# A change to a kernel

A Trainium2 kernel in Tile for eight cores. Each change is traced through the code before it is run; then its result is given, and at the end why.

## The inputs

From the reference program:

~~~python
D_MODEL = 1024
BATCH = 1
SEQ = 512
DEPTH = 1
GLA_HEADS = 4
GLA_DK = 128
GLA_DV = 256
GLA_GATE_RANK = 16
GLA_TAU = 16.0
GLA_CHUNK = 64
NSA_HEADS = 8
NSA_GROUPS = 2
NSA_REP = NSA_HEADS // NSA_GROUPS
NSA_DH = 64
NSA_CMP_LEN = 32
NSA_CMP_STRIDE = 16
NSA_SLC_LEN = 64
NSA_N_SEL = 16
NSA_WINDOW = 512
NSA_Q_BLOCK = 128
D_FF = 2816
RMS_EPS = 1e-6
NEG = -1e30
GLA_QK_W = GLA_HEADS * GLA_DK
GLA_V_W = GLA_HEADS * GLA_DV
NSA_Q_W = NSA_HEADS * NSA_DH
NSA_KV_W = NSA_GROUPS * NSA_DH
NSA_GATE_W = NSA_HEADS * 3
IN_SPLITS = (GLA_QK_W, GLA_QK_W, GLA_V_W, GLA_V_W, GLA_GATE_RANK,
             NSA_Q_W, NSA_KV_W, NSA_KV_W, NSA_KV_W, NSA_KV_W, NSA_KV_W, NSA_KV_W,
             NSA_GATE_W, D_MODEL, D_MODEL)
IN_WIDTH = 4 * GLA_QK_W // 2 + 2 * GLA_V_W + GLA_GATE_RANK + NSA_Q_W + 6 * NSA_KV_W + NSA_GATE_W + 2 * D_MODEL
kernel_name = 'gla_nsa_hybrid_block'
_drawn_inputs = setup_float32
def setup_float32(seed: int = 0) -> dict:
    key = jax.random.key(0)
    ks = jax.random.split(key, 24)
    f32 = jnp.float32
    def normal(k, shape, fan_in):
        return jax.random.normal(k, shape, f32) * (fan_in ** -0.5)
    def gain(k, shape):
        return 1.0 + 0.1 * jax.random.normal(k, shape, f32)
    Ld = DEPTH
    return {
        'x': jax.random.normal(ks[0], (BATCH, SEQ, D_MODEL), f32),
        'norm_mix_pre': gain(ks[1], (Ld, D_MODEL)),
        'norm_mix_post': gain(ks[2], (Ld, D_MODEL)),
        'norm_ffn_pre': gain(ks[3], (Ld, D_MODEL)),
        'norm_ffn_post': gain(ks[4], (Ld, D_MODEL)),
        'w_in': normal(ks[5], (Ld, D_MODEL, IN_WIDTH), D_MODEL),
        'gla_w_alpha2': normal(ks[6], (Ld, GLA_GATE_RANK, GLA_QK_W), GLA_GATE_RANK),
        'gla_b_alpha': 0.1 * jax.random.normal(ks[7], (Ld, GLA_QK_W), f32),
        'gla_norm_g': gain(ks[8], (Ld, GLA_DV)),
        'nsa_cmp_pe_k': 0.1 * jax.random.normal(ks[9], (Ld, NSA_CMP_LEN, NSA_DH), f32),
        'nsa_cmp_w1_k': normal(ks[10], (Ld, NSA_CMP_LEN * NSA_DH, NSA_DH), NSA_CMP_LEN * NSA_DH),
        'nsa_cmp_w2_k': normal(ks[11], (Ld, NSA_DH, NSA_DH), NSA_DH),
        'nsa_cmp_pe_v': 0.1 * jax.random.normal(ks[12], (Ld, NSA_CMP_LEN, NSA_DH), f32),
        'nsa_cmp_w1_v': normal(ks[13], (Ld, NSA_CMP_LEN * NSA_DH, NSA_DH), NSA_CMP_LEN * NSA_DH),
        'nsa_cmp_w2_v': normal(ks[14], (Ld, NSA_DH, NSA_DH), NSA_DH),
        'w_proj_gla': normal(ks[15], (Ld, GLA_V_W, D_MODEL), GLA_V_W),
        'w_proj_nsa': normal(ks[16], (Ld, NSA_Q_W, D_MODEL), NSA_Q_W),
        'w_out': normal(ks[17], (Ld, D_MODEL, D_MODEL), D_MODEL),
        'w_ffn_gate': normal(ks[18], (Ld, D_MODEL, D_FF), D_MODEL),
        'w_ffn_up': normal(ks[19], (Ld, D_MODEL, D_FF), D_MODEL),
        'w_ffn_down': normal(ks[20], (Ld, D_FF, D_MODEL), D_FF),
    }
def setup_float32(seed=0):
    import zlib
    import numpy as np
    out = dict(_drawn_inputs(seed))
    spreads = {}
    factors = {'nsa_cmp_pe_k': 8.0}
    for name, (base, spread) in spreads.items():
        noise = np.random.default_rng([zlib.crc32(name.encode()), seed]).standard_normal(out[name].shape)
        drawn = base * np.exp(spread * noise) if base else spread * noise
        out[name] = jnp.asarray(drawn.astype(out[name].dtype))
    for name, factor in factors.items():
        out[name] = (out[name] * factor).astype(out[name].dtype)
    return out
def setup_inputs():
    return {k: jnp.asarray(v).astype(jnp.bfloat16) for k, v in setup_float32(0).items()}
~~~

## The kernel

This version passes the check below. Parts that the changes do not touch are left out, as marked.

~~~python
import ml_dtypes
import numpy as np
from concourse import mybir
import concourse.bass as bass
from concourse.masks import make_identity
AX = ("core_a", "core_b", "hbm")
BF = mybir.dt.bfloat16
F32 = mybir.dt.float32
ACTF = mybir.ActivationFunctionType
ALU = mybir.AluOpType
GROUPS = [list(range(8))]
def input_shard_spec():
    col = (None, None, AX)
    return {
        "x": (None, AX, None),
        "w_ffn_gate": col,
        "w_ffn_up": col,
        "w_proj_gla": col,
        "w_proj_nsa": col,
        "nsa_cmp_w1_k": (None, AX, None),
        "nsa_cmp_w1_v": (None, AX, None),
    }
def kernel(tc, ins, outs):
# ... lines 24 to 56 left out
    ENG = mybir.EngineType
    with contextlib.ExitStack() as st:
        P = st.enter_context(tc.sbuf_pool(name="p", bufs=1))
        PS = st.enter_context(tc.psum_pool(name="ps", bufs=8))
        def ps(shape, dtype=F32, name="bank"):
            return PS.tile(shape, dtype, name=name, tag="bank")
        TF = st.enter_context(tc.sbuf_pool(name="tf", bufs=8))
        E8 = st.enter_context(tc.sbuf_pool(name="e8", bufs=3))
        TB = st.enter_context(tc.sbuf_pool(name="tbp", bufs=4))
        W16 = st.enter_context(tc.sbuf_pool(name="w16", bufs=4))
        SM = st.enter_context(tc.sbuf_pool(name="smp", bufs=7))
        def sb(shape, dtype, name):
            return P.tile(shape, dtype, name=name)
        def tf(shape, dtype, name):
            return TF.tile(shape, dtype, name=name, tag="tf")
        def tb(shape, dtype, name):
            return TB.tile(shape, dtype, name=name, tag="tb")
        def e8(shape, dtype, name):
            return E8.tile(shape, dtype, name=name, tag="e8")
        def w16(shape, dtype, name):
            return W16.tile(shape, dtype, name=name, tag="w16")
        st.enter_context(tc.manual_schedule(engines={ENG.PE, ENG.DVE, ENG.Activation, ENG.SP, ENG.Pool}))
        DEP = mybir.DependencyInfo(mybir.DependencyClass.Sync, mybir.DependencyReason.DATA)
        issued = []
        def load(out, in_, depth=5, after=None):
            d = nc.sync.dma_start(out=out, in_=in_)
            if len(issued) >= depth:
                tc.add_manual_dep(d.ins, issued[-depth].ins.name, DEP, reason="bounded load queue")
            if after is not None:
                tc.add_manual_dep(d.ins, after.ins.name, DEP, reason="load behind an exchange")
            issued.append(d)
            return d
        def exchange(dst, src, **kw):
            with tc.collective(replica_groups=GROUPS, shared_outs=[dst], sems=1) as cc:
                (r,) = cc.sems
                inc = cc.remote_dma_broadcast_einops(dst, src, remote_sem=r, **kw)
                cc.wait_inc(r, inc, acquire=[dst])
        rbs = w16([128, 1320 + 8 * 180 + 512], BF, "rbs")
        x2 = rbs[:, 2760:3272]
# ... lines 96 to 100 left out
        xo = sb([128, 2, 256], BF, "xo")
# ... lines 102 to 154 left out
        cc0 = first.enter_context(tc.collective(replica_groups=GROUPS, shared_outs=[*[hT[:, j] for j in range(4)], wra[:], wrk[:], w1all[:], kvall[:]], sems=8))
        def send(cc, i, dst, src, **kw):
            inc = cc.remote_dma_broadcast_einops(dst, src, remote_sem=cc.sems[i], **kw)
            cc.wait_inc(cc.sems[i], inc, acquire=[dst])
        idle = sb([128, 512], BF, "idle")
        nc.vector.memset(idle[:].bitcast(mybir.dt.int32), 0)
        def warm(n, cols_=512):
            wb = ps([128, 512], F32, "warm")
            for _ in range(n):
                nc.tensor.matmul(wb[:, 0:cols_], lhsT=idle[:, 0:128], rhs=idle[:, 0:cols_], start=True, stop=True)
        KO = (0, 4, 1, 5, 2, 6, 3, 7)
# ... lines 166 to 197 left out
        def hk(n):
            return hT[:, n // 2, n % 2].rearrange("p r t -> p (r t)")
# ... lines 200 to 222 left out
        q2 = [sb([67, 512], BF, f"q2{b}") for b in range(2)]
        nc.gpsimd.memset(q1[64:67], 1.0)
        nc.gpsimd.memset(q1[64:65], 0.0)
        for b in range(2):
            nc.gpsimd.memset(q2[b][64:67], 1.0)
        nc.gpsimd.memset(kca[0:64], 0.0)
        rstm = sb([128, 8, 64], BF, "rstm")
        nc.gpsimd.memset(rstm[:], 1.0)
        nc.gpsimd.memset(rstm[:, :, 0:1], 0.0)
        vaug = sb([128, 4, 2, 65], BF, "vaug")
        nc.gpsimd.memset(vaug[:, :, :, 64:65], 1.0)
        attn = sb([128, 512], BF, "attn")
        nc.gpsimd.memset(attn[:].bitcast(mybir.dt.int32), 0)
        vcbd = sb([128, 4, 65], BF, "vcbd")
        nc.gpsimd.memset(vcbd[:], 0.0)
        for i in range(4):
            nc.gpsimd.memset(vcbd[32 * i:32 * i + 32, i, 64:65], 1.0)
        hs = sb([128, 32], BF, "hs")
        nc.gpsimd.memset(hs[:], 0.0)
        ppid = nc.gpsimd.partition_id()
        pgrp4 = (ppid // 4) * 4
        def projT(w, m, name, out=None, ks=range(8)):
            out = ps([m, 512], F32, name) if out is None else out
            for n in ks:
                nc.tensor.matmul(out[:], lhsT=w(KO[n]), rhs=hk(n), start=(n == 0), stop=(n == 7))
            return out
        nm = [sb([128, 4], BF, f"nm{b}") for b in range(2)]
        def maxrow(b):
            pm = ps([128, 512], F32, "pm")
            for i in range(4):
                nc.tensor.matmul(pm[64:65, 128 * i:128 * i + 128], lhsT=nm[b][:, i:i + 1], rhs=ident[:], start=True, stop=True)
            nc.scalar.copy(out=q2[b][64:65, :], in_=pm[64:65, :])
        v_sb = sb([128, 4, 128], BF, "v_sb")
        ge = sb([128, 4, 3], F32, "ge")
        def ptok(i, copy=nc.vector.tensor_copy):
            tok = slice(128 * i, 128 * i + 128)
            pt = ps([128, 131], F32, "pt")
            for n in range(8):
                nc.tensor.matmul(pt[:], lhsT=hk(n)[:, tok], rhs=wtok[:, KO[n], 0:131], start=(n == 0), stop=(n == 7))
            copy(out=v_sb[:, i], in_=pt[:, 0:128])
            nc.scalar.activation(out=ge[:, i], in_=pt[:, 128:131], func=ACTF.Exp, scale=-1.0)
        def pass2(b, mid=None, late=None):
            m = None
            pts = []
            ta, tb_, tc_ = [ps([128, 512], F32, "s2") for _ in range(3)]
            s2s = [ta[:, 0:512], tb_[:, 0:384], tc_[:, 0:256], tb_[:, 384:512]]
            for j in (0, 1, 3, 2):
                n = 512 - 128 * j
                nc.tensor.matmul(s2s[j], lhsT=kaug[b][:, 128 * j:128 * j + 128], rhs=q2[b][:, 128 * j:512], start=True, stop=False, skip_group_check=True)
                nc.tensor.matmul(s2s[j][:, 0:128], lhsT=ident[:], rhs=msk[:, 1, :], start=False, stop=True, skip_group_check=True)
                if j == 0 and mid:
                    m = mid()
            for j in range(4):
                pj = sb([128, 512 - 128 * j], BF, f"P{b}{j}")
                nc.scalar.activation(out=pj[:], in_=s2s[j], func=ACTF.Exp)
                if j == 0 and late:
                    late()
                pts.append(pj)
            return pts, m
        O = [None] * 3
        osum = [sb([128, 4, 64], F32, f"osum{b}") for b in range(3)]
        obf = sb([128, 4, 64], BF, "obf")
        def pv(b, pts):
            O[1 + b] = ps([128, 4, 65], F32, f"O{1 + b}")
            for i in range(4):
                for j in range(i + 1):
                    nc.tensor.matmul(O[1 + b][:, i], lhsT=pts[j][:, 128 * (i - j):128 * (i - j) + 128], rhs=vaug[:, j, b], start=(j == 0), stop=(j == i))
        ge1 = sb([128, 4, 3], F32, "ge1")
        dens = [sb([128, 4], F32, f"den{b}") for b in range(3)]
        def den(b):
            nc.vector.scalar_tensor_tensor(out=dens[b][:], in0=O[b][:, :, 64], scalar=1e-30, in1=ge1[:, :, b], op0=ALU.max, op1=ALU.mult)
        def inv(b):
            nc.vector.reciprocal(out=dens[b][:], in_=dens[b][:])
        def weigh(b):
            nc.vector.tensor_tensor(out=osum[b][:], in0=O[b][:, :, 0:64], in1=dens[b][:].unsqueeze(2).to_broadcast([128, 4, 64]), op=ALU.mult)
        def sigm(out, src, name):
            e = tf([128, 512], F32, name + "_e")
            nc.scalar.activation(out=e[:], in_=src, func=ACTF.Exp, scale=-1.0)
            nc.scalar.activation(out=e[:], in_=e[:], func=ACTF.Ln, bias=1.0)
            nc.scalar.activation(out=out, in_=e[:], func=ACTF.Exp, scale=-1.0)
        SHIFT = 1.0 / 16
        t = {}
        def mm8(out, lhs, rhs):
            for n in range(8):
                nc.tensor.matmul(out, lhsT=lhs(KO[n], n), rhs=rhs(KO[n], n), start=(n == 0), stop=(n == 7))
        def act(out, in_, func, **kw):
            nc.scalar.activation(out=out, in_=in_, func=func, **kw)
        pk = projT(lambda k: wk[:, k], 128, "pk")
        cps2 = ps([128, 18], BF, "cps2")
        nc.tensor.transpose(cps2[:], colrows[:], ident[0:18, 0:18])
# ... lines 313 to 316 left out
        nc.vector.tensor_copy(out=kvc0[:, 496:512], in_=ppe[:, 0:16])
        pnq = projT(lambda k: wra[:, k, 0:80], 80, "pnq")
        aT = tb([80, 512], BF, "aT")
        nc.vector.tensor_copy(out=aT[64:80], in_=pnq[64:80])
# ... lines 321 to 368 left out
        wo = w16([128, 8, 1024], BF, "wo")
        def load_wo(lo, hi, after=None):
            for i in range(lo, hi):
                load(wo[:, i], ins["w_out"][0].rearrange("(k p) c -> p k c", p=128)[:, i], after=after if i == lo else None)
        load_wo(0, 3)
        gpm = sb([128, 256], BF, "gpm")
        gpf = sb([128, 256], BF, "gpf")
        wfg = sb([128, 8, 384], BF, "wfg")
        wfu = sb([128, 8, 352], BF, "wfu")
        ffnv = {n_: ins[n_][0].rearrange("(k p) c -> p k c", p=128) for n_ in ("w_ffn_gate", "w_ffn_up")}
        def load_ffn(lo, hi, after=None):
            for i in range(lo, hi):
                load(wfg[:, 2 * i:2 * i + 2, 0:352], ins["w_ffn_gate"][0].rearrange("(k p) c -> p k c", p=128)[:, 2 * i:2 * i + 2], after=after if i == lo else None)
                load(wfu[:, 2 * i:2 * i + 2], ins["w_ffn_up"][0].rearrange("(k p) c -> p k c", p=128)[:, 2 * i:2 * i + 2])
        FT = ((0, 128), (128, 128), (256, 96))
        wd = [w16([128, 8, 1024], BF, f"wd{j}") for j in range(3)]
        wdv = ins["w_ffn_down"][0].rearrange("(r f) c -> f r c", f=352)
        def load_gain(t_, nm_):
            for q in range(4):
                nc.sync.dma_start(out=t_[32 * q:32 * q + 32, :], in_=ins[nm_][0:1, 256 * q:256 * q + 256].to_broadcast([32, 256]))
        def load_down(j, after=None, rs=range(8)):
            f0, fn = FT[j]
            for i in rs:
                load(wd[j][0:fn, i], wdv[f0:f0 + fn, i], after=after if i == rs[0] else None)
# ... lines 393 to 395 left out
        act(eb[:], bcum[:], ACTF.Exp, scale=SHIFT)
        pq = projT(lambda k: wq[:, k], 128, "pq")
        ke = sb([128, 512], BF, "ke")
        nc.vector.tensor_mul(out=ke[:], in0=pk[:], in1=enb[:])
        nc.vector.tensor_scalar(out=ge1[:], in0=ge[:], scalar1=1.0, scalar2=None, op0=ALU.add)
        qe = sb([128, 512], BF, "qe")
        nc.vector.scalar_tensor_tensor(out=qe[:], in0=pq[:], scalar=128.0 ** -0.5, in1=eb[:], op0=ALU.mult, op1=ALU.mult)
        def group_keys():
            for b in range(2):
                for hf in range(2):
                    nc.vector.tensor_copy(out=kaug[b][0:64, 256 * hf:256 * hf + 256], in_=kvall[64 * hf:64 * hf + 64, bass.ds(vgrp4 + b, 1), 0:256].rearrange("p o c -> p (o c)"))
        def group_cmp():
            for u_ in range(2):
                for hf in range(2):
                    nc.gpsimd.tensor_copy(out=kvc[64 * u_:64 * u_ + 64, 256 * hf:256 * hf + 256], in_=kvall[64 * hf:64 * hf + 64, bass.ds(pgrp4 + 2 + u_, 1), 0:256].rearrange("p o c -> p (o c)"))
            nc.gpsimd.tensor_copy(out=kvc0[:, 0:496], in_=kvc[:, 0:496])
        def group_values():
            for b in range(2):
                nc.gpsimd.tensor_copy(out=vaug[:, :, b, 0:64].rearrange("p i (e c) -> p e i c", e=2), in_=kvall[:, bass.ds(pgrp4 + 2 * b, 2), 256:384].rearrange("p e (i c) -> p e i c", i=4))
        def s1mm(b, mid=None):
            ta, tb_, tc_ = [ps([128, 512], F32, "s1") for _ in range(3)]
            t["s1", b] = [ta[:, 384:512], tb_[:, 0:256], ta[:, 0:384], tc_[:, 0:512]]
            for i in (2, 0, 1, 3):
                n = 128 * (i + 1)
                if i == 3 and mid:
                    mid()
                s1 = t["s1", b][i]
                nc.tensor.matmul(s1, lhsT=q1[:, 128 * i:128 * i + 128], rhs=kaug[b][:, 0:n], start=True, stop=False, skip_group_check=True)
                nc.tensor.matmul(s1[:, n - 128:n], lhsT=ident[:], rhs=msk[:, 0, :], start=False, stop=True, skip_group_check=True)
        def s1max(b, i):
            nc.vector.tensor_reduce(out=nm[b][:, i:i + 1], in_=t["s1", b][i], axis=mybir.AxisListType.X, op=ALU.max, negate=True)
        Tn = [SM.tile([128, 128], F32, name=f"T{n}", tag="T") for n in range(7)]
        Sb = [sb([128, 128], BF, f"S{n}") for n in range(7)]
        dcol = lambda m: eb[:, 64 * m + 63:64 * m + 64]
        def updates():
            t["pu"] = [ps([128, 4, 128], F32, "pu") for _ in range(2)]
            for n in range(7):
                b0 = 64 * (n % 2)
                nc.tensor.matmul(t["pu"][n % 2][:, n // 2], lhsT=keT[b0:b0 + 64, n // 2], rhs=v_sb[b0:b0 + 64, n // 2], start=True, stop=True)
        def chain(n):
            pu = t["pu"][n % 2][:, n // 2]
            if n == 0:
                nc.vector.tensor_copy(out=Tn[0][:], in_=pu)
            else:
                nc.vector.scalar_tensor_tensor(out=Tn[n][:], in0=Tn[n - 1][:], scalar=dcol(n - 1), in1=pu, op0=ALU.mult, op1=ALU.add)
            act(Sb[n][:], Tn[n][:], ACTF.Copy, scale=dcol(n))
        uall = e8([128, 2, 8, 256], BF, "uall")
        onall = e8([128, 2, 8, 128], BF, "onall")
        ssa = sb([128, 8, 4], F32, "ssa")
        mixr = sb([128, 2, 8, 32], BF, "mixr")
        second = st.enter_context(contextlib.ExitStack())
        cc1 = second.enter_context(tc.collective(replica_groups=GROUPS, shared_outs=[ssa[:], uall[:, 0], uall[:, 1], onall[:, 0], onall[:, 1], mixr[:, 0], mixr[:, 1]], sems=7))
        group_cmp()
        pke = ps([128, 4, 128], BF, "pke")
        for i in range(4):
            nc.tensor.transpose(pke[:, i], ke[:, 128 * i:128 * i + 128], ident[:])
        keT = sb([128, 4, 128], BF, "keT")
        nc.scalar.copy(out=keT[:], in_=pke[:])
        group_keys()
        pr = projT(lambda k: wr[:, k], 128, "pr", ks=range(0, 2))
        pat = ps([128, 512], F32, "pat")
        for i in range(4):
# ... lines 458 to 461 left out
        s1mm(0)
        projT(lambda k: wr[:, k], 128, "pr", out=pr, ks=range(2, 8))
        sre = tf([128, 512], F32, "sre")
        sr = tf([128, 512], F32, "sr")
        prc = tf([128, 512], F32, "prc")
        for n in range(7):
            chain(n)
            if n == 3:
                act(sre[:], pr[:], ACTF.Exp, scale=-1.0)
            if n == 5:
                nc.scalar.copy(out=prc[:], in_=pr[:])
        group_values()
        ph = ps([128, 32], F32, "ph")
        for l in range(32):
            for a in (0, 64):
                src = kvc0[a:a + 64, l:l + 497] if l < 16 else kvc[a:a + 64, l:l + 497]
                nc.tensor.matmul(ph[a:a + 64, :], lhsT=w1v[a:a + 64, l], rhs=src.rearrange("p (o n) -> p o n", o=1)[:, 0, ::16], start=(l == 0), stop=(l == 31))
        gsg = sb([128, 2, 512], BF, "gsg")
        def pmg1(lo, hi):
            t["pm2"] = projT(lambda k: wmg[:, k, 1], 128, "pmg", out=t.get("pm2"), ks=range(lo, hi))
        def pmg0(lo, hi):
            pm = projT(lambda k: wmg[:, k, 0], 128, "pmg", out=t.get("pm"), ks=range(lo, hi))
            t["pm"] = pm
        for i in (2, 0, 1, 3):
# ... lines 486 to 488 left out
        h1 = sb([128, 31], F32, "h1")
        nc.vector.tensor_scalar(out=h1[:], in0=ph[:, 0:31], scalar1=hb[:], scalar2=None, op0=ALU.add)
        he = sb([128, 31], F32, "he")
        po = ps([128, 512], F32, "po")
# ... lines 493 to 500 left out
        act(osq[:], po[:], ACTF.Square)
        act(sre[:], sre[:], ACTF.Ln, bias=1.0)
        maxrow(0)
        act(he[:], h1[:], ACTF.Exp, scale=-1.0)
        act(he[:], he[:], ACTF.Ln, bias=1.0)
        act(he[:], he[:], ACTF.Exp, scale=-1.0)
        act(sr[:], sre[:], ACTF.Exp, scale=-1.0)
        ssm = sb([128, 4], F32, "ssm")
        def mid():
            t["pss"] = ps([128, 192], F32, "pss")
            for i in range(4):
                nc.tensor.matmul(t["pss"][:, i:i + 1], lhsT=osq[:, 128 * i:128 * i + 128], rhs=ones[:], start=True, stop=True)
        s1mm(1, mid)
        pss = t["pss"]
        pmg0(2, 4)
        s1max(1, 2)
        ssmdone = nc.vector.tensor_copy(out=ssm[:], in_=pss[:, 0:4])
        send(cc1, 0, ssa[:], ssm[:], repeat="R p c -> S p R c")
        nc.gpsimd.tensor_mul(out=sr[:], in0=sr[:], in1=prc[:])
        load_wo(3, 7, ssmdone)
        s1max(1, 0)
        nc.vector.tensor_mul(out=hs[:, 0:31], in0=h1[:], in1=he[:])
        s1max(1, 1)
        s1max(1, 3)
        pts0, _ = pass2(0)
        nc.tensor.matmul(pss[0:64, 64:96], lhsT=w2bd[0:64], rhs=hs[0:64], start=True, stop=True)
        for i in range(4):
# ... lines 528 to 530 left out
        ms = sb([128, 4], F32, "gms")
        nc.vector.tensor_add(out=ms[:], in0=ssa[:, bass.ds(vhead * 2, 1), :].rearrange("p o c -> p (o c)"), in1=ssa[:, bass.ds(vhead * 2 + 1, 1), :].rearrange("p o c -> p (o c)"))
        grs = sb([128, 4], F32, "grs")
        act(grs[:], ms[:], ACTF.Ln, scale=1.0 / 256, bias=epsc[:])
        act(grs[:], grs[:], ACTF.Exp, scale=-0.5)
        pmg0(4, 6)
        psc = ps([128, 4, 32], F32, "psc")
        nc.tensor.matmul(psc[:], lhsT=ident[:], rhs=msk[:, 2, :], start=True, stop=False, skip_group_check=True)
        for i in range(4):
            nc.tensor.matmul(psc[:, i], lhsT=q1[:, 128 * i:128 * i + 128], rhs=kca[:], start=False, stop=(i == 3), skip_group_check=True)
        maxrow(1)
        ug = tf([128, 512], F32, "ug")
        nc.vector.scalar_tensor_tensor(out=ug[:], in0=po[:], scalar=cols[:, 16:17], in1=sr[:], op0=ALU.mult, op1=ALU.mult)
        grb = tb([128, 4, 128], BF, "grb")
        nc.vector.tensor_copy(out=grb[:], in_=grs[:].unsqueeze(2).to_broadcast([128, 4, 128]))
        mc = sb([128, 4], F32, "mc")
        pv(0, pts0)
        pmg0(6, 8)
        nc.vector.reduce_max(out=mc[:], in_=psc[:], axis=mybir.AxisListType.X)
        den(1)
        nc.vector.tensor_scalar(out=mc[:], in0=mc[:], scalar1=-1e20, scalar2=None, op0=ALU.max)
        inv(1)
        sc = sb([128, 4, 32], F32, "sc")
        nc.vector.tensor_sub(out=sc[:], in0=psc[:], in1=mc[:].unsqueeze(2).to_broadcast([128, 4, 32]))
        def rms_rows():
            prb = ps([128, 512], F32, "prb")
            for i in range(4):
                nc.tensor.matmul(prb[:, 128 * i:128 * i + 128], lhsT=grb[:, i], rhs=ident[:], start=True, stop=True)
            return prb
        pc = sb([128, 128], BF, "pc")
        pts1, prb = pass2(1, rms_rows, lambda: act(pc[:], sc[:].rearrange("p a b -> p (a b)"), ACTF.Exp))
        u = sb([128, 2, 256], BF, "u")
        halves = lambda a: a.rearrange("p (r g t) -> p g r t", g=2, t=32)
        for g in range(2):
            udone = nc.vector.tensor_mul(out=u[:, g].rearrange("p (r t) -> p r t", r=8), in0=halves(prb[:])[:, g], in1=halves(ug[:])[:, g])
            send(cc1, 1 + g, uall[:, g], u[:, g], repeat="R p c -> S p R c")
        load_gain(gpm, "norm_mix_post")
        ppc = ps([128, 128], BF, "ppc")
        nc.tensor.transpose(ppc[:], pc[:], ident[:])
        pcT = sb([128, 128], BF, "pcT")
        nc.vector.tensor_copy(out=pcT[:], in_=ppc[:])
        weigh(1)
        O[0] = ps([128, 4, 65], F32, "O0")
        pmg1(0, 2)
        nc.tensor.matmul(O[0][:].rearrange("p a b -> p (a b)"), lhsT=pcT[:], rhs=vcbd[:].rearrange("p a b -> p (a b)"), start=True, stop=True)
        pv(1, pts1)
        pmg1(2, 6)
        sigm(gsg[:, 0], t["pm"][:], "mg0")
        den(0)
        inv(0)
        weigh(0)
        nc.vector.tensor_add(out=osum[1][:], in0=osum[1][:], in1=osum[0][:])
        den(2)
        inv(2)
        weigh(2)
        nc.vector.tensor_add(out=obf[:], in0=osum[1][:], in1=osum[2][:])
        pmg1(6, 8)
        sigm(gsg[:, 1], t["pm2"][:], "mg1")
        nc.scalar.preload_act_table_set("abs_reciprocal_sqrt_and_small")
        pot = ps([128, 2, 128], BF, "pot")
        for i in range(4):
            h0 = 64 * (i // 2)
            nc.tensor.transpose(pot[h0:h0 + 64, i % 2], obf[:, i], ident[:])
        onT = tb([128, 2, 128], BF, "onT")
        onTdone = []
        for g in range(2):
            onTdone.append(nc.vector.tensor_copy(out=onT[:, g].rearrange("p (s t) -> p s t", s=4), in_=halves(pot[:].rearrange("p a b -> p (a b)"))[:, g]))
            send(cc1, 3 + g, onall[:, g], onT[:, g], repeat="R p c -> S p R c")
        load_wo(7, 8, onTdone[0])
        load_ffn(0, 4)
        nc.gpsimd.tensor_copy(out=wpn[64:128].bitcast(mybir.dt.int32), in_=wpn[0:64].bitcast(mybir.dt.int32))
        t1 = tb([128, 2, 256], BF, "t1")
        mix = tb([128, 2, 256], BF, "mix")
        t2 = tb([128, 2, 256], BF, "t2")
        pg = [ps([128, 256], F32, "pg") for _ in range(2)]
        def mgla(g, rs):
            for r in rs:
                nc.tensor.matmul(pg[g][:], lhsT=wpg[:, r], rhs=uall[:, g, r], start=(r == 0), stop=(r == 7))
        mgla(0, range(8))
        mgla(1, range(0, 4))
        for g in range(2):
            if g:
                mgla(1, range(4, 8))
            nc.vector.tensor_mul(out=t1[:, g].rearrange("p (r t) -> p r t", r=8), in0=halves(gsg[:, 0])[:, g], in1=pg[g][:].rearrange("p (r t) -> p r t", r=8))
            pn = [ps([128, 128], F32, "pn") for _ in range(2)]
            for r in range(8):
                for hf in range(2):
                    rows_ = slice(64 * hf, 64 * hf + 64)
                    nc.tensor.matmul(pn[hf][:], lhsT=wpn[rows_, r], rhs=onall[rows_, g, r], start=(r == 0), stop=(r == 7))
            for hf in range(2):
                tk = slice(128 * hf, 128 * hf + 128)
                nc.vector.tensor_mul(out=t2[:, g, tk].rearrange("p (s t) -> p s t", s=4), in0=halves(gsg[:, 1])[:, g, 4 * hf:4 * hf + 4], in1=pn[hf][:].rearrange("p (s t) -> p s t", s=4))
            mixed = nc.vector.tensor_add(out=mix[:, g], in0=t1[:, g], in1=t2[:, g])
            send(cc1, 5 + g, mixr[:, g], mix[:, g].rearrange("p (s t) -> p s t", s=8), rearrange="R p S t -> S p R t")
        warm(4)
        second.close()
        load_down(0, mixed, range(0, 3))
        nc.gpsimd.tensor_copy(out=wfg[:, :, 352:384], in_=wfu[:, :, 320:352])
        G = range(2)
        K2 = (0, 2, 4, 6, 1, 3, 5, 7)
        def tall(out, lhs, w, fn, g, rs=range(8), first=True, last=True):
            for r in rs:
                for q in range(4):
                    nc.tensor.matmul(out[32 * q:32 * q + 32, :], lhsT=lhs(r), rhs=w[0:fn, r, 256 * q:256 * q + 256], start=(first and r == 0), stop=(last and r == 7), tile_position=(0, 32 * q))
        def squares(src, name):
            ss = sb([128, 1], F32, name + "_ss")
            junk = tf([128, 256], BF, name + "_junk")
            nc.scalar.activation(out=junk[:], in_=src, func=ACTF.Square, accum_out=ss[:])
            return ss
        def rstd(ss, name):
            p2 = ps([128, 1], F32, name + "_ps")
            nc.tensor.matmul(p2[:], lhsT=pairm[:], rhs=ss[:], start=True, stop=True)
            rs = sb([128, 1], F32, name + "_rs")
            nc.scalar.activation(out=rs[:], in_=p2[:], func=ACTF.Abs_reciprocal_sqrt, scale=1.0 / 1024, bias=epsc[:])
            return rs
        h2t = e8([128, 2, 2, 8, 128], BF, "h2t")
        g3 = cols[:, 8:16].rearrange("p (q j) -> p j q", j=2)
        x1 = sb([128, 2, 256], F32, "x1")
        rsm = sb([128, 2, 32], F32, "rsm")
        rsb = sb([128, 2, 256], F32, "rsb")
        FT2 = (128, 128, 128)
        pgs, pus = {}, {}
        def ffmm(out, w, j, g, ns):
            for n in ns:
                k = K2[n]
                nc.tensor.matmul(out[:].rearrange("p (r t) -> p r t", r=8), lhsT=w[:, k, 128 * j:128 * j + 128], rhs=h2t[:, g, k % 2, :, 32 * (k // 2):32 * (k // 2) + 32], start=(n == 0), stop=(n == 7))
        def gate_up0(g, half):
            if (0, g) not in pgs:
                pgs[0, g] = ps([128, 256], F32, "pgt")
                pus[0, g] = ps([128, 256], F32, "pup")
            for n in range(4 * half, 4 * half + 4, 2):
                ffmm(pgs[0, g], wfg, 0, g, (n, n + 1))
                ffmm(pus[0, g], wfu, 0, g, (n, n + 1))
        def gate_up(j, g):
            pgs[j, g] = ps([128, 256], F32, "pgt")
            ffmm(pgs[j, g], wfg, j, g, range(8))
            if j == 1:
                pus[j, g] = ps([128, 256], F32, "pup")
                ffmm(pus[j, g], wfu, j, g, range(8))
                return
            pus[j, g] = ps([128, 128], F32, "pup")
            for n in range(8):
                k = K2[n]
                for hf in range(2):
                    nc.tensor.matmul(pus[j, g][64 * hf:64 * hf + 64].rearrange("p (r t) -> p r t", r=4), lhsT=wfu[:, k, 256:320], rhs=h2t[:, g, k % 2, 4 * hf:4 * hf + 4, 32 * (k // 2):32 * (k // 2) + 32], start=(n == 0), stop=(n == 7))
        py = [ps([128, 256], F32, "py") for _ in G]
        mixl = lambda g: (lambda r: mixr[:, g, r])
        pyg = [tf([128, 256], F32, "pyg") for _ in G]
        x1b = [tb([128, 256], BF, "x1b") for _ in G]
        mine = [sb([128, 2, 128], BF, f"h2_mine{g}") for g in G]
        def residual(g, rs):
            return nc.vector.scalar_tensor_tensor(out=x1b[g][:], in0=pyg[g][:], scalar=rs[:], in1=xo[:, g], op0=ALU.mult, op1=ALU.add)
        def turned(g):
            tp = ps([128, 2, 128], BF, "h2_tp")
            for j in range(2):
                nc.tensor.transpose(tp[:, j], x1b[g][:, 128 * j:128 * j + 128], ident[:])
            return tp
        def sent(cc, g, tp):
            for j in range(2):
                d = nc.vector.tensor_tensor(out=mine[g][:, j].rearrange("p (q t) -> p q t", q=4), in0=tp[:, j].rearrange("p (q t) -> p q t", q=4), in1=g3[:, j].unsqueeze(2).to_broadcast([128, 4, 32]), op=ALU.mult)
                send(cc, 2 * g + j, h2t[:, g, j], mine[g][:, j], repeat="R p c -> S p R c")
            return d
        def statistics(cc, g, rs):
            diag = sb([32, 32], F32, f"diag{g}")
            nc.vector.tensor_scalar(out=diag[:], in0=ident[0:32, 0:32], scalar1=rs[0:32], scalar2=None, op0=ALU.mult)
            prs = ps([128, 32], F32, "prs")
            nc.tensor.matmul(prs[:], lhsT=onesf[0:32], rhs=diag[:], start=True, stop=True)
            d = nc.vector.tensor_copy(out=rsm[:, g], in_=prs[:])
            send(cc, 4 + g, rsb[:, g].rearrange("p (r t) -> p r t", r=8), rsm[:, g], repeat="R p t -> S p R t")
            return d
        with tc.collective(replica_groups=GROUPS, shared_outs=[*[h2t[:, g, j] for g in G for j in range(2)], *[rsb[:, g].rearrange("p (r t) -> p r t", r=8) for g in G]], sems=6) as cc:
            tall(py[0], mixl(0), wo, 128, 0)
            ssA = squares(py[0][:], "n1A")
            nc.vector.tensor_mul(out=pyg[0][:], in0=py[0][:], in1=gpm[:])
            tall(py[1], mixl(1), wo, 128, 1, rs=range(0, 4))
            rsA = rstd(ssA, "n1A")
            tall(py[1], mixl(1), wo, 128, 1, rs=range(4, 8))
            residual(0, rsA)
            warm(2)
            tpA = turned(0)
            ssB = squares(py[1][:], "n1B")
            s2A = squares(x1b[0][:], "n2A")
            mineA = sent(cc, 0, tpA)
            load_down(0, mineA, range(3, 5))
            rsB = rstd(ssB, "n1B")
            r2A = rstd(s2A, "n2A")
            warm(3)
            nc.vector.tensor_mul(out=pyg[1][:], in0=py[1][:], in1=gpm[:])
            residual(1, rsB)
            statistics(cc, 0, r2A)
            s2B = squares(x1b[1][:], "n2B")
            tpB = turned(1)
            mineB = sent(cc, 1, tpB)
            load_down(0, mineB, range(5, 7))
            gate_up0(0, 0)
            r2B = rstd(s2B, "n2B")
            gate_up0(0, 1)
            nc.scalar.preload_act_table_set("silu_and_others")
            minedone = statistics(cc, 1, r2B)
            gate_up(1, 0)
            for g, rs in ((0, rsA), (1, rsB)):
                nc.vector.scalar_tensor_tensor(out=x1[:, g], in0=pyg[g][:], scalar=rs[:], in1=xo[:, g], op0=ALU.mult, op1=ALU.add)
        load_down(0, minedone, range(7, 8))
        load_down(1)
        load_down(2)
        load_gain(gpf, "norm_ffn_post")
        acts = sb([128, 3, 2, 8, 32], BF, "acts")
        fin = e8([128, 2, 8, 256], BF, "fin")
        third = st.enter_context(contextlib.ExitStack())
        cc2 = third.enter_context(tc.collective(replica_groups=GROUPS, shared_outs=[*[acts[0:FT[j][1], j, g] for g in G for j in range(3)], *[fin[64 * h:64 * h + 64, g] for g in G for h in range(2)]], sems=10))
        sgs = {}
        def glu_a(j, g):
            fn = FT[j][1]
            gs = tf([128, 256], F32, "gs")
            nc.vector.tensor_mul(out=gs[0:fn], in0=pgs[j, g][0:fn], in1=rsb[0:fn, g])
            sg = sgs[j, g] = tf([128, 256], F32, "sg")
            nc.scalar.activation(out=sg[0:fn], in_=gs[0:fn], func=ACTF.Silu)
        def glu_b(j, g):
            fn = FT[j][1]
            sg = sgs[j, g]
            nc.vector.tensor_mul(out=sg[0:fn], in0=sg[0:fn], in1=rsb[0:fn, g])
            ac = tb([128, 256], BF, "ac")
            if j < 2:
                nc.vector.tensor_mul(out=ac[:], in0=pus[j, g][:], in1=sg[:])
            else:
                nc.vector.tensor_mul(out=ac[64:96], in0=pgs[j, g][96:128], in1=sg[64:96])
                for hf in range(2):
                    tk = slice(128 * hf, 128 * hf + 128)
                    nc.vector.tensor_mul(out=ac[0:64, tk], in0=pus[j, g][64 * hf:64 * hf + 64], in1=sg[0:64, tk])
            send(cc2, 3 * g + j, acts[0:fn, j, g], ac[0:fn].rearrange("p (s t) -> p s t", s=8), rearrange="R p S t -> S p R t")
        pf = [ps([128, 256], F32, "pf") for _ in G]
        pfg = [tf([128, 256], F32, "pfg") for _ in G]
        yb = [tb([128, 256], BF, "yb") for _ in G]
        def down(j, g, rs=range(8)):
            fn = FT[j][1]
            tall(pf[g], lambda r: acts[0:fn, j, g, r], wd[j], fn, g, rs=rs, first=(j == 0), last=(j == 2))
        ov = outs[0][0].rearrange("(r g t) (q c) -> g q t r c", r=8, g=2, q=4)
        def finish(g, rs):
            nc.vector.scalar_tensor_tensor(out=yb[g][:], in0=pfg[g][:], scalar=rs[:], in1=x1[:, g], op0=ALU.mult, op1=ALU.add)
            for h in range(2):
                sl = slice(64 * h, 64 * h + 64)
                send(cc2, 6 + 2 * g + h, fin[sl, g], yb[g][sl], repeat="R p c -> S p R c")
        def store(g, q, eng):
            eng.dma_start(out=ov[g, q], in_=fin[32 * q:32 * q + 32, g])
# ... lines 775 to 812 left out
~~~

## The check

Each version is built for the chip and then run in the instruction-level simulator with its race detector on. The run must end, and the outputs must be finite and agree with the reference within bounds. A version can fail by a data race, a semaphore race, a deadlock, NaN or inf, wrong values, a read of memory that it has not written, or a refusal by the build. The simulator fills memory that was never written with NaN and refuses most reads of bytes that still belong to an earlier tile. Tile gives a tile its slot at its first write; tiles of one tag take their slots in the order in which the code first writes them, while other ready work may be reordered; a deadlock over slots is found when the kernel is built.

## Change 1, to the kernel above

~~~diff
--- before.py
+++ after.py
@@ -261,7 +261,7 @@
                 nc.tensor.matmul(pt[:], lhsT=hk(n)[:, tok], rhs=wtok[:, KO[n], 0:131], start=(n == 0), stop=(n == 7))
             copy(out=v_sb[:, i], in_=pt[:, 0:128])
             nc.scalar.activation(out=ge[:, i], in_=pt[:, 128:131], func=ACTF.Exp, scale=-1.0)
-        def pass2(b, mid=None, late=None):
+        def pass2(b, mid=None):
             m = None
             pts = []
             ta, tb_, tc_ = [ps([128, 512], F32, "s2") for _ in range(3)]
@@ -275,8 +275,6 @@
             for j in range(4):
                 pj = sb([128, 512 - 128 * j], BF, f"P{b}{j}")
                 nc.scalar.activation(out=pj[:], in_=s2s[j], func=ACTF.Exp)
-                if j == 0 and late:
-                    late()
                 pts.append(pj)
             return pts, m
         O = [None] * 3
@@ -440,11 +438,14 @@
                 nc.vector.scalar_tensor_tensor(out=Tn[n][:], in0=Tn[n - 1][:], scalar=dcol(n - 1), in1=pu, op0=ALU.mult, op1=ALU.add)
             act(Sb[n][:], Tn[n][:], ACTF.Copy, scale=dcol(n))
         uall = e8([128, 2, 8, 256], BF, "uall")
-        onall = e8([128, 2, 8, 128], BF, "onall")
+        onall = sb([128, 2, 8, 128], BF, "onall")
         ssa = sb([128, 8, 4], F32, "ssa")
         mixr = sb([128, 2, 8, 32], BF, "mixr")
+        G = range(2)
+        h2t = e8([128, 2, 2, 8, 128], BF, "h2t")
+        rsb = sb([128, 2, 256], F32, "rsb")
         second = st.enter_context(contextlib.ExitStack())
-        cc1 = second.enter_context(tc.collective(replica_groups=GROUPS, shared_outs=[ssa[:], uall[:, 0], uall[:, 1], onall[:, 0], onall[:, 1], mixr[:, 0], mixr[:, 1]], sems=7))
+        cc1 = second.enter_context(tc.collective(replica_groups=GROUPS, shared_outs=[ssa[:], uall[:, 0], uall[:, 1], onall[:, 0], onall[:, 1], mixr[:, 0], mixr[:, 1], *[h2t[:, g, j] for g in G for j in range(2)], *[rsb[:, g].rearrange("p (r t) -> p r t", r=8) for g in G]], sems=13))
         group_cmp()
         pke = ps([128, 4, 128], BF, "pke")
         for i in range(4):
@@ -545,7 +546,6 @@
         nc.vector.tensor_copy(out=grb[:], in_=grs[:].unsqueeze(2).to_broadcast([128, 4, 128]))
         mc = sb([128, 4], F32, "mc")
         pv(0, pts0)
-        pmg0(6, 8)
         nc.vector.reduce_max(out=mc[:], in_=psc[:], axis=mybir.AxisListType.X)
         den(1)
         nc.vector.tensor_scalar(out=mc[:], in0=mc[:], scalar1=-1e20, scalar2=None, op0=ALU.max)
@@ -558,12 +558,14 @@
                 nc.tensor.matmul(prb[:, 128 * i:128 * i + 128], lhsT=grb[:, i], rhs=ident[:], start=True, stop=True)
             return prb
         pc = sb([128, 128], BF, "pc")
-        pts1, prb = pass2(1, rms_rows, lambda: act(pc[:], sc[:].rearrange("p a b -> p (a b)"), ACTF.Exp))
+        act(pc[:], sc[:].rearrange("p a b -> p (a b)"), ACTF.Exp)
+        pts1, prb = pass2(1, rms_rows)
         u = sb([128, 2, 256], BF, "u")
         halves = lambda a: a.rearrange("p (r g t) -> p g r t", g=2, t=32)
         for g in range(2):
             udone = nc.vector.tensor_mul(out=u[:, g].rearrange("p (r t) -> p r t", r=8), in0=halves(prb[:])[:, g], in1=halves(ug[:])[:, g])
             send(cc1, 1 + g, uall[:, g], u[:, g], repeat="R p c -> S p R c")
+        load_wo(7, 8, udone)
         load_gain(gpm, "norm_mix_post")
         ppc = ps([128, 128], BF, "ppc")
         nc.tensor.transpose(ppc[:], pc[:], ident[:])
@@ -571,33 +573,32 @@
         nc.vector.tensor_copy(out=pcT[:], in_=ppc[:])
         weigh(1)
         O[0] = ps([128, 4, 65], F32, "O0")
-        pmg1(0, 2)
+        pmg0(6, 8)
         nc.tensor.matmul(O[0][:].rearrange("p a b -> p (a b)"), lhsT=pcT[:], rhs=vcbd[:].rearrange("p a b -> p (a b)"), start=True, stop=True)
         pv(1, pts1)
-        pmg1(2, 6)
+        pmg1(0, 7)
         sigm(gsg[:, 0], t["pm"][:], "mg0")
         den(0)
         inv(0)
         weigh(0)
+        den(2)
         nc.vector.tensor_add(out=osum[1][:], in0=osum[1][:], in1=osum[0][:])
-        den(2)
         inv(2)
         weigh(2)
         nc.vector.tensor_add(out=obf[:], in0=osum[1][:], in1=osum[2][:])
-        pmg1(6, 8)
-        sigm(gsg[:, 1], t["pm2"][:], "mg1")
-        nc.scalar.preload_act_table_set("abs_reciprocal_sqrt_and_small")
         pot = ps([128, 2, 128], BF, "pot")
         for i in range(4):
             h0 = 64 * (i // 2)
             nc.tensor.transpose(pot[h0:h0 + 64, i % 2], obf[:, i], ident[:])
+        pmg1(7, 8)
+        sigm(gsg[:, 1], t["pm2"][:], "mg1")
+        nc.scalar.preload_act_table_set("abs_reciprocal_sqrt_and_small")
         onT = tb([128, 2, 128], BF, "onT")
         onTdone = []
         for g in range(2):
             onTdone.append(nc.vector.tensor_copy(out=onT[:, g].rearrange("p (s t) -> p s t", s=4), in_=halves(pot[:].rearrange("p a b -> p (a b)"))[:, g]))
             send(cc1, 3 + g, onall[:, g], onT[:, g], repeat="R p c -> S p R c")
-        load_wo(7, 8, onTdone[0])
-        load_ffn(0, 4)
+        load_ffn(0, 4, onTdone[1])
         nc.gpsimd.tensor_copy(out=wpn[64:128].bitcast(mybir.dt.int32), in_=wpn[0:64].bitcast(mybir.dt.int32))
         t1 = tb([128, 2, 256], BF, "t1")
         mix = tb([128, 2, 256], BF, "mix")
@@ -607,10 +608,10 @@
             for r in rs:
                 nc.tensor.matmul(pg[g][:], lhsT=wpg[:, r], rhs=uall[:, g, r], start=(r == 0), stop=(r == 7))
         mgla(0, range(8))
-        mgla(1, range(0, 4))
+        mgla(1, range(0, 3))
         for g in range(2):
             if g:
-                mgla(1, range(4, 8))
+                mgla(1, range(3, 8))
             nc.vector.tensor_mul(out=t1[:, g].rearrange("p (r t) -> p r t", r=8), in0=halves(gsg[:, 0])[:, g], in1=pg[g][:].rearrange("p (r t) -> p r t", r=8))
             pn = [ps([128, 128], F32, "pn") for _ in range(2)]
             for r in range(8):
@@ -623,10 +624,7 @@
             mixed = nc.vector.tensor_add(out=mix[:, g], in0=t1[:, g], in1=t2[:, g])
             send(cc1, 5 + g, mixr[:, g], mix[:, g].rearrange("p (s t) -> p s t", s=8), rearrange="R p S t -> S p R t")
         warm(4)
-        second.close()
         load_down(0, mixed, range(0, 3))
-        nc.gpsimd.tensor_copy(out=wfg[:, :, 352:384], in_=wfu[:, :, 320:352])
-        G = range(2)
         K2 = (0, 2, 4, 6, 1, 3, 5, 7)
         def tall(out, lhs, w, fn, g, rs=range(8), first=True, last=True):
             for r in rs:
@@ -643,11 +641,9 @@
             rs = sb([128, 1], F32, name + "_rs")
             nc.scalar.activation(out=rs[:], in_=p2[:], func=ACTF.Abs_reciprocal_sqrt, scale=1.0 / 1024, bias=epsc[:])
             return rs
-        h2t = e8([128, 2, 2, 8, 128], BF, "h2t")
         g3 = cols[:, 8:16].rearrange("p (q j) -> p j q", j=2)
         x1 = sb([128, 2, 256], F32, "x1")
         rsm = sb([128, 2, 32], F32, "rsm")
-        rsb = sb([128, 2, 256], F32, "rsb")
         FT2 = (128, 128, 128)
         pgs, pus = {}, {}
         def ffmm(out, w, j, g, ns):
@@ -688,7 +684,7 @@
         def sent(cc, g, tp):
             for j in range(2):
                 d = nc.vector.tensor_tensor(out=mine[g][:, j].rearrange("p (q t) -> p q t", q=4), in0=tp[:, j].rearrange("p (q t) -> p q t", q=4), in1=g3[:, j].unsqueeze(2).to_broadcast([128, 4, 32]), op=ALU.mult)
-                send(cc, 2 * g + j, h2t[:, g, j], mine[g][:, j], repeat="R p c -> S p R c")
+                send(cc, 7 + 2 * g + j, h2t[:, g, j], mine[g][:, j], repeat="R p c -> S p R c")
             return d
         def statistics(cc, g, rs):
             diag = sb([32, 32], F32, f"diag{g}")
@@ -696,40 +692,41 @@
             prs = ps([128, 32], F32, "prs")
             nc.tensor.matmul(prs[:], lhsT=onesf[0:32], rhs=diag[:], start=True, stop=True)
             d = nc.vector.tensor_copy(out=rsm[:, g], in_=prs[:])
-            send(cc, 4 + g, rsb[:, g].rearrange("p (r t) -> p r t", r=8), rsm[:, g], repeat="R p t -> S p R t")
+            send(cc, 11 + g, rsb[:, g].rearrange("p (r t) -> p r t", r=8), rsm[:, g], repeat="R p t -> S p R t")
             return d
-        with tc.collective(replica_groups=GROUPS, shared_outs=[*[h2t[:, g, j] for g in G for j in range(2)], *[rsb[:, g].rearrange("p (r t) -> p r t", r=8) for g in G]], sems=6) as cc:
-            tall(py[0], mixl(0), wo, 128, 0)
-            ssA = squares(py[0][:], "n1A")
-            nc.vector.tensor_mul(out=pyg[0][:], in0=py[0][:], in1=gpm[:])
-            tall(py[1], mixl(1), wo, 128, 1, rs=range(0, 4))
-            rsA = rstd(ssA, "n1A")
-            tall(py[1], mixl(1), wo, 128, 1, rs=range(4, 8))
-            residual(0, rsA)
-            warm(2)
-            tpA = turned(0)
-            ssB = squares(py[1][:], "n1B")
-            s2A = squares(x1b[0][:], "n2A")
-            mineA = sent(cc, 0, tpA)
-            load_down(0, mineA, range(3, 5))
-            rsB = rstd(ssB, "n1B")
-            r2A = rstd(s2A, "n2A")
-            warm(3)
-            nc.vector.tensor_mul(out=pyg[1][:], in0=py[1][:], in1=gpm[:])
-            residual(1, rsB)
-            statistics(cc, 0, r2A)
-            s2B = squares(x1b[1][:], "n2B")
-            tpB = turned(1)
-            mineB = sent(cc, 1, tpB)
-            load_down(0, mineB, range(5, 7))
-            gate_up0(0, 0)
-            r2B = rstd(s2B, "n2B")
-            gate_up0(0, 1)
-            nc.scalar.preload_act_table_set("silu_and_others")
-            minedone = statistics(cc, 1, r2B)
-            gate_up(1, 0)
-            for g, rs in ((0, rsA), (1, rsB)):
-                nc.vector.scalar_tensor_tensor(out=x1[:, g], in0=pyg[g][:], scalar=rs[:], in1=xo[:, g], op0=ALU.mult, op1=ALU.add)
+        tall(py[0], mixl(0), wo, 128, 0)
+        ssA = squares(py[0][:], "n1A")
+        nc.vector.tensor_mul(out=pyg[0][:], in0=py[0][:], in1=gpm[:])
+        tall(py[1], mixl(1), wo, 128, 1, rs=range(0, 4))
+        rsA = rstd(ssA, "n1A")
+        tall(py[1], mixl(1), wo, 128, 1, rs=range(4, 8))
+        residual(0, rsA)
+        warm(2)
+        tpA = turned(0)
+        ssB = squares(py[1][:], "n1B")
+        s2A = squares(x1b[0][:], "n2A")
+        mineA = sent(cc1, 0, tpA)
+        load_down(0, mineA, range(3, 5))
+        rsB = rstd(ssB, "n1B")
+        r2A = rstd(s2A, "n2A")
+        warm(3)
+        nc.vector.tensor_mul(out=pyg[1][:], in0=py[1][:], in1=gpm[:])
+        residual(1, rsB)
+        statistics(cc1, 0, r2A)
+        s2B = squares(x1b[1][:], "n2B")
+        tpB = turned(1)
+        mineB = sent(cc1, 1, tpB)
+        load_down(0, mineB, range(5, 7))
+        gate_up0(0, 0)
+        r2B = rstd(s2B, "n2B")
+        gate_up0(0, 1)
+        nc.scalar.preload_act_table_set("silu_and_others")
+        minedone = statistics(cc1, 1, r2B)
+        gate_up(1, 0)
+        for g, rs in ((0, rsA), (1, rsB)):
+            nc.vector.scalar_tensor_tensor(out=x1[:, g], in0=pyg[g][:], scalar=rs[:], in1=xo[:, g], op0=ALU.mult, op1=ALU.add)
+        nc.gpsimd.tensor_copy(out=wfg[:, :, 352:384], in_=wfu[:, :, 320:352])
+        second.close()
         load_down(0, minedone, range(7, 8))
         load_down(1)
         load_down(2)
~~~

### Trace

1. Hunks in the diff's order.
- `pass2` loses `late`; `act(pc…)` moves ahead of it. ACT order; tiles `pc`, `sc`, P1*.
- `onall` leaves tag e8 for pool p. `G`, `h2t` (e8) and `rsb` move above cc1. cc1 gets six more shared outputs and 13 semaphores.
- `pmg0(6, 8)` moves behind `pass2(1)`; `pmg1` splits as (0,7),(7,8), the last trip behind the `pot` transposes. Tag bank.
- `load_wo(7, 8)` now waits on `udone`; `load_ffn` on `onTdone[1]`. SP queue.
- `den(2)` moves one DVE place earlier.
- `mgla(1)` splits 3+5 instead of 4+4.
- `second.close()` and the `wfg` tail copy move behind `gate_up(1, 0)`; the second collective's `with` is removed.
- `sent` uses semaphores 7+2g+j, `statistics` 11+g.

2. Semaphore indices. Inside cc1: ssa uses 0, uall 1 and 2, onall 3 and 4, mixr 5 and 6. `send(cc, 7 + 2 * g + j…)` gives 7, 8 for g=0 and 9, 10 for g=1. `send(cc, 11 + g…)` gives 11 and 12. That is 13 indices for `sems=13`, each with one send and one `wait_inc`. Shared outputs are 7+4+2=13. Could two increments meet one wait? No index repeats, so the one-to-one mapping closes it. The Trainium skill gives 256 hardware semaphores per core; it does not say how many one collective may take.

3. e8 slots. `uall` is 2·8·256·2 = 8192 bytes, `h2t` is 2·2·8·128·2 = 8192. The pool has three slots. By `hk`, hT holds 4·2·512 elements, also 8192 bytes; its allocation is left out. If hT is in e8, the old set at cc1 was hT, uall, onall. The new set is hT, uall, h2t. Can h2t need a slot while hT is still read by `pmg1(7, 8)`? It takes the place that onall had, so two e8 outputs still have to be available at cc1's opening and not three. Had `onall` stayed in e8, a fourth tile would have waited for hT, whose last read comes after the opening; the move of `onall` to `sb` removes that cycle. Then `fin` is the next e8 tile and can take hT's slot: cc2, which declares it in `shared_outs`, opens behind every `pmg1`.

4. Remote writes into h2t and rsb before the local core is ready. Peers may send h2t early, as no second opening stands between. Both tiles are declared at cc1's opening, which needs their bytes free. rsb is in pool p with one owner; h2t is never used for another purpose before its sends. Nothing local writes either, so an early arrival overwrites nothing.

5. Readers within the open collective. `tall(py[0], mixl(0)…)` now reads mixr before the close. What makes PE wait? `cc.wait_inc(cc.sems[i], inc, acquire=[dst])` stands in `send`, per destination, before the read in code order. The same mechanism orders `mgla` on uall and `pn` on onall, which already precede any close. h2t is read in `gate_up0` after sends 7 to 10 for its g: `gate_up0(0, 0)` reads only g=0, and `gate_up(1, 0)` too. rsb is first read in `glu_a`, after the close. No read depends on the removed close alone.

6. Waits removed with the close: source bytes. onT and mix are tb tiles and sources of sends. x1b then needs tb slots, with the collective still open. Does release of onT need the close, giving a cycle with DVE's `residual`? tb has four slots; cc2 sends six `ac` tiles and then two `yb` from that same tag without a printed close between them, and both kinds feed sends of cc2. So a send's source is released by its own completion, not by the collective's end. x1b waits for DMA completion, which needs nothing DVE does later.

7. Space. onall adds 2·8·128·2 = 4096 bytes per partition in pool p; e8 stays at 3·8192. h2t and rsb only move. Many tiles are in the left-out lines, so the total cannot be formed; this stays a risk.

8. ACT order. `act(pc…)` now precedes all four exps of `pass2(1)`. It needs `sc`, which needs `psc`, `mc`, and DVE in order behind `den(1)`, `inv(1)`. `den(1)` needs `pv(0, pts0)`, issued on PE before `pass2(1)`. The q2 copy of `maxrow(1)` is earlier on ACT. Does `sc` need anything PE issues inside `pass2(1)`? It does not: `ug` and `grb` before it read `po`, `sr` and `grs`, all earlier. So PE may fill s2 banks while ACT waits, without a cycle.

9. PSUM banks at that point. During `pass2(1)`: pm (mg0), O1, three s2, prb, and psc until `sc`: seven of eight, with pss and the maxrow bank released by copies of earlier products (the readers of pss's second half are left out). Afterwards ppc, O0, O2, then pm2 at `pmg1(0, 7)`, which formerly came before O0. prb goes with the two u products, s2 with the exps, O1 with `weigh(1)`. None of those readers waits on a later PE instruction. At `pot`, held are at most pm, O0, O2, pm2 and pot, with older banks draining.

10. Accumulation. `pmg0(6, 8)` continues `t["pm"]` with stop at n=7, before `sigm(gsg[:, 0]…)`. `pmg1(0, 7)` starts pm2 at n=0; `pmg1(7, 8)` stops it. The four `pot` transposes go between. Do they clear pm2's bits? The Trainium skill says a transpose clears only its own bank, and two live tiles are in different banks, so the open sum survives. `mgla(1)` covers r=0,1,2 then 3 to 7: start once, stop once.

11. PE waiting at `pot`. It needs obf: DVE `den(2)`, add, `inv(2)`, `weigh(2)`. `den(2)` reads O2 from `pv(1, pts1)`, already issued. obf needs no gsg value. `sigm(gsg[:, 1]…)` follows `pmg1(7, 8)`, and t2 reads gsg[:, 1] later. tf order remains mg0_e, mg1_e. Closed.

12. SP loads. `udone` exists as the last product of the g loop; `onTdone[1]` is appended at g=1. Neither product needs wo[7] or FFN weights; wo got its slot at `load_wo(0, 3)`. wo[7] is read first by `tall` at r=7, behind the load in code. Could bounded depth create a loop? `issued[-depth]` always points backward, so no.

13. The `wfg` tail. Columns 352:384 are written only by the Pool copy. Printed calls before it are j=0 (0:128) and j=1 (128:256). Only j=2 (256:384) reads the tail, and no printed j=2 call precedes the copy. Its operands are SBUF, legal for Pool, and wfu's loads come earlier. The j=2 calls fall in left-out lines, after this point.

14. Names. `G` precedes its comprehension uses; `cc` survives only as a parameter; `late` has no printed caller left.

15. Weighing: no printed line yields a cycle, a reused increment or an unwritten read. The riskiest new access is the peers' write into h2t during cc1, closed by `h2t` in cc1's `shared_outs` together with `onall = sb(...)`, which frees its slot. Remaining doubt is the 4096 bytes and builder limits on a larger collective. The forecast is a pass.

Verdict before the run: it passes the check (chance of passing: 79 in 100).

### Result

The version passed the check.

## Why change 1 passed

A near version deadlocked:

~~~text
concourse.bass_interp.DeadlockException: Deadlock detected!
Tile h2t_491 (needed by I-493, InstRemoteDMABroadcastHostgenTriggerAnt from kernel.py::448) is waiting for a slot of tag 'e8' of pool 'e8' (bufs=3); all of that tag's slots are held by hT_166, onall_488, uall_487.
If the tiles on a line above must be live at the same time, raise bufs= for their tag or give some of them another tag.
Core 0, ins I-494, InstRegisterAlu from kernel.py::448 deadlocked waiting for instruction I-493, InstRemoteDMABroadcastHostgenTriggerAnt from kernel.py::448 to start in instruction I-494
[cut]
~~~

From that version to this one:

~~~diff
--- before.py
+++ after.py
@@ -439,5 +439,5 @@
             act(Sb[n][:], Tn[n][:], ACTF.Copy, scale=dcol(n))
         uall = e8([128, 2, 8, 256], BF, "uall")
-        onall = e8([128, 2, 8, 128], BF, "onall")
+        onall = sb([128, 2, 8, 128], BF, "onall")
         ssa = sb([128, 8, 4], F32, "ssa")
         mixr = sb([128, 2, 8, 32], BF, "mixr")
~~~

The change opens one collective over what were two, so `h2t` must own an e8 slot when cc1 opens, together with the other shared outputs. The e8 pool has `bufs=3`. The near version's message lists the holders: "all of that tag's slots are held by hT_166, onall_488, uall_487", while `h2t_491` waits, needed by I-493, a remote-broadcast trigger; I-494 waits for I-493 to start.

hT cannot give up its slot at that point: `hk(n)` is still read afterwards by `projT(lambda k: wr[:, k]…)`, `pmg0` and `pmg1`. That code lies behind cc1's opening, so the wait likely closes on itself; the message does not name the instruction that holds hT.

The one differing line, `onall = sb([128, 2, 8, 128], BF, "onall")`, takes onall out of the tag. The holders become hT, uall and h2t: three tiles in three slots. In the kernel before the change the third place was onall's, and h2t was declared after `second.close()`, behind hT's last printed reader.

The consumers lost nothing with the removed close: `cc.wait_inc(cc.sems[i], inc, acquire=[dst])` orders each later read of mixr, h2t and rsb behind that buffer's own count. The slot rule comes from the message and the code.

On a chip. No chip run of this version is shown, and a pass in the simulator leaves that open.

The trace in hindsight. The forecast was right. Step 3 decided it: it counted hT, uall and h2t against three slots and named the cycle that an e8 `onall` would have made. Its premise, "If hT is in e8", rested on a left-out allocation; the message's `hT_166` among the e8 holders confirms it.

Step 9 is right that pm2 formerly came before O0: a tile gets its slot at its first write, and in the old code `pmg1(0, 2)` wrote pm2 before the matmul that first wrote O0, although the call `O[0] = ps(…)` stood above both. Step 14 is inexact in "`cc` survives only as a parameter": `exchange` still binds its own with `as cc`, which changes nothing here.

Other numbers recount: 13 semaphores, 13 outputs, 8192 and 4096 bytes. Steps 7 and 9 rested partly on left-out lines. The pass settles the doubts over space and the builder's acceptance of 13 semaphores.

To carry over. When two collectives are merged, count the tiles of each tag that must hold slots at the earlier opening, including tiles whose last reader comes after it, against `bufs`.
